# A change to a kernel

A Trainium2 kernel in raw Bass. Each change is traced through the code before it is run; then its result is given, and at the end why.

## The inputs

From the reference program:

~~~python
D_MODEL = 1024
BATCH = 1
SEQ = 256
DEPTH = 1
N_BRANCH = 4
BRANCH_W = D_MODEL // 2
DN_HEADS = 4
DN_DK = BRANCH_W // DN_HEADS
DN_DV = BRANCH_W // DN_HEADS
DN_CHUNK = 64
CONV_W = 4
GM_GROUPS = 4
GM_CH = BRANCH_W // GM_GROUPS
GM_CHUNK = 128
SW_HEADS = 8
SW_KV_HEADS = 2
SW_HD = BRANCH_W // SW_HEADS
SW_WINDOW = 128
SW_BLOCK = 128
MEM_LEN = 256
XM_HEADS = 4
XM_HD = BRANCH_W // XM_HEADS
EPS = 1e-6
NEG_INF = -1e30
IN_SPLITS = [
    3 * BRANCH_W,
    BRANCH_W,
    DN_HEADS,
    DN_HEADS,
    2 * BRANCH_W,
    BRANCH_W,
    SW_HEADS * SW_HD,
    SW_KV_HEADS * SW_HD,
    SW_KV_HEADS * SW_HD,
    BRANCH_W,
    XM_HEADS * XM_HD,
    BRANCH_W,
    N_BRANCH * D_MODEL,
]
D_IN = sum(IN_SPLITS)
DEPTH_2 = 2
N_MIXERS = 2
RMS_EPS = 1e-6
FFN_HIDDEN = 2816
Q_BLOCK = 128
NEG = -1e30
MLA_HEADS = 16
MLA_Q_LORA = 384
MLA_KV_LORA = 256
MLA_NOPE = 64
MLA_ROPE = 32
MLA_V = 64
ROPE_THETA = 10000.0
NSA_HEADS = 16
NSA_GROUPS = 4
NSA_QK = 64
NSA_V = 64
def setup_inputs(seed=0):
    out = dict(first_inputs(seed))
    for name, value in second_inputs(seed + 1).items():
        if name != "x":
            out[name + "_2"] = value
    return out
def setup_inputs(seed=0):
    import zlib
    import numpy as np
    out = dict(_drawn_inputs(seed))
    spreads = {}
    factors = {'norm_mem': 5.956,
     'sinks': 6.086,
     'ffn_norm_a_2': 8.0,
     'mix_norm_2': 8.0,
     'ffn_norm_b_2': 8.0,
     'final_norm_2': 32.648,
     'mla_q_norm_2': 8.0,
     'mla_kv_norm_2': 8.0,
     'nsa_cmp_pos_k_2': 22.44,
     'nsa_cmp_pos_v_2': 30.912,
     'rel_bias_2': 4.884}
    for name, (base, spread) in spreads.items():
        noise = np.random.default_rng([zlib.crc32(name.encode()), seed]).standard_normal(out[name].shape)
        drawn = base * np.exp(spread * noise) if base else spread * noise
        out[name] = __import__('jax').numpy.asarray(drawn.astype(out[name].dtype))
    for name, factor in factors.items():
        out[name] = (out[name] * factor).astype(out[name].dtype)
    return out
~~~

## The kernel

This version passes the check below. Parts that the changes do not touch are left out, as marked.

~~~python
import numpy as np
from contextlib import ExitStack
import concourse.bass as bass
from concourse import mybir
F32 = mybir.dt.float32
F32R = mybir.dt.float32r
ALU = mybir.AluOpType
ACT = mybir.ActivationFunctionType
AX = mybir.AxisListType
P = 128
S = 256
TT = S // P
# ... lines 13 to 15 left out
CW = TW // KC
SLOTS = 3
EPS = 1e-6
NEG = -1e30
# ... lines 20 to 27 left out
NSA_H, NSA_G, NSA_D = 16, 4, 64
NSA_R = NSA_H // NSA_G
CMP_L, CMP_ST = 32, 16
NCMP = (S - CMP_L) // CMP_ST + 1
BUCKETS = 32
PAIRS = TT * DN_H
BRANCH = [3, 1, 2, 0]
FIRST = [[f"gate{BRANCH[0]}{half}{g}" for g in range(2)] for half in range(2)]
FIRST_UP = [f"up{BRANCH[0]}{half}" for half in range(2)]
def plan():
# ... lines 38 to 43 left out
    for n in BRANCH[1:]:
        for half in range(2):
            t += [f"gate{n}{half}0", f"gate{n}{half}1", f"up{n}{half}"]
# ... lines 47 to 60 left out
PLAN = plan()
# ... lines 62 to 66 left out
TILE = {n: i for i, n in enumerate(PLAN)}
# ... lines 68 to 86 left out
for _n, _w in (("ident", 128), ("gains", 128), ("upto", 128), ("before", 128), ("ones", 128), ("causal", 256),
# ... lines 88 to 91 left out
def constants():
# ... lines 93 to 97 left out
    put("ident", (i == j) * 1.0)
# ... lines 99 to 102 left out
    put("causal", np.where(dist >= 0, 0.0, NEG))
# ... lines 104 to 122 left out
    hot = np.zeros((BUCKETS + 1, 2 * S), np.float32)
    hot[bucket, np.arange(2 * S)] = 1.0
    hot[BUCKETS] = dist < 0
    return con, level.reshape(P, LEVELS * P), hot
def lay_out(a):
# ... lines 128 to 146 left out
    def put(name, t):
        stream[TILE[name], :, :t.shape[1]] = t
# ... lines 149 to 160 left out
    for n in range(NBR):
        for h in range(2):
            for g in range(2):
                put(f"gate{n}{h}{g}", cols(w_in, o_g + D * n + 512 * h + CW * g))
            put(f"up{n}{h}", cols(a["w_up"][0, n], 512 * h, 512))
# ... lines 166 to 169 left out
    for f in range(4):
        ab, l = "ab"[f % 2], f // 2
        g, u, d = (a[f"ffn_{ab}_w_{x}_2"][l] for x in ("gate", "up", "down"))
# ... lines 173 to 191 left out
    put("ng", narrow(win_n, 2560, 3 * NSA_H))
# ... lines 193 to 205 left out
    con, level, hot = constants()
# ... lines 207 to 210 left out
    tbl = np.full((BUCKETS + 1, NSA_H), NEG, np.float32)
    tbl[:BUCKETS] = a["rel_bias_2"]
    arrays = {
        "stream": stream, "x": tok(a["x"]), "mem": tok(a["mem"]), "row": row, "con": con,
        "level": level, "hot": hot,
        "spatial": a["spatial_w"][0].transpose(1, 0, 2), "bucket_bias": tbl,
# ... lines 217 to 223 left out
def build(nc, A, out):
    ctx = ExitStack()
    with ctx:
# ... lines 227 to 254 left out
                nc.sbuf_tensor("ytl", [P, NBR, 4, S], F32R) as ytl:
# ... lines 256 to 261 left out
        late = sb("late", [P, 7168])
        ps = [ctx.enter_context(nc.psum_tensor(f"ps{i}", [P, 512], F32)) for i in range(4)]
# ... lines 264 to 266 left out
        line = nc.dram_tensor("bias_by_distance", (NSA_H, 2 * S), F32).ap()
        def carve(memory, sizes, base=0):
            got, at = {}, base
            for name, size in sizes:
                got[name] = memory[:, at:at + size]
                at += size
            assert at <= memory.shape[1], (at, sizes)
            return got
        def c_(name, w):
            return con[:, CON[name]:CON[name] + w]
        ident, upto, before, ones = (c_(n, P) for n in ("ident", "upto", "before", "ones"))
        causal, window = c_("causal", 256), c_("window", 256)
# ... lines 279 to 289 left out
        at_buf = carve(scr, [("s", 1024), ("p", 1024)])
        at_s = [at_buf["s"][:, 0:512], at_buf["s"][:, 512:1024], xs[:, 0, 0:512]]
        at_p = [at_buf["p"][:, 512 * i:512 * i + 512] for i in range(2)]
        xm = carve(scr, [("k", 1024), ("v", 1040), ("q", 1024), ("z", 1024), ("y", 1024)], 2048)
        sw = carve(scr, [("v", 272), ("k", 1024), ("q", 2048), ("z", 1024), ("y", 1024)], 7184)
        gm = carve(scr, [("u", 1024), ("z", 1024), ("v", 1024), ("w", 512), ("wt", 512), ("sq", 1024)], 2048)
        dn = carve(scr, [("cin", 3120), ("cact", 3072), ("tok", 3072), ("kb", 1024), ("rw", 512),
                         ("kt", 1024), ("qt", 1024), ("qgt", 512), ("kd", 512)])
        mg = carve(scr, [("sg", 2048), ("prod", 2048), ("m", 2048), ("o", 2048), ("post", 1024)])
        ff = carve(scr, [("sg", 512), ("h", 512), ("g", 512), ("u", 512)])
        ml = carve(scr, [("buf", 2048), ("q", 4096), ("k", 4096), ("y", 2048), ("v1", 1040)])
        mlc = carve(late, [("rot", 512), ("kr", 512)], 1280)
        mls = carve(late, [("kv", 512), ("kvn", 512), ("diag", 512), ("v0", 1040)], 4352)
        mlb = carve(scr, [("sq", 1280), ("rows", 512)])
        ch_ = yth.rearrange("p n k s -> p (n k) s")[:, 4:9]
        cl_ = ytl.rearrange("p n k s -> p (n k) s")[:, 0:5]
        ns = carve(scr, [("q", 2048), ("qs", 4096), ("ks", 2048), ("bias", 4096), ("xk", 1280),
                         ("gt", 256)])
# ... lines 308 to 314 stand in the diff
                sems[name] = ctx.enter_context(nc.semaphore(name))
            return sems[name]
        raw_here = [s_(f"raw_here{i}") for i in range(SLOTS)]
        w_high, w_low, w_used = s_("w_high"), s_("w_low"), s_("w_used")
# ... lines 319 to 365 left out
        TURNS = {
            "mem": (xs, 8, "mem") + NTM, "pre": (xs, 8, "pre", nth, ntl),
            "ym": (as3(xm["y"], TT), 4, None, yth[:, 0], ytl[:, 0]),
            "yc": (as3(sw["y"], TT), 4, None, yth[:, 2], ytl[:, 2]),
# ... lines 370 to 383 left out
        def pe_turn(pe, name, waits={}):
            src = TURNS[name][0]
            for b, count, chunks in turn_banks(name):
                if b in waits:
                    pe.wait_ge(*waits[b])
                for c in chunks:
                    for t in range(TT):
                        at = 256 * (c - 2 * b) + P * t
                        last = nc.tensor.transpose(turn_bank(name, b)[:, at:at + P], src[:, t, P * c:P * c + P], ident)
                last.then_inc(turned, 1)
        def act_turn(act, name, banks=slice(None)):
            _, _, gain, high_, _ = TURNS[name]
            for b, count, chunks in turn_banks(name)[banks]:
# ... lines 397 to 400 left out
                else:
                    for c in chunks:
                        at = 256 * (c - 2 * b)
                        last = nc.scalar.activation(high_[:, c, :], ps[b][:, at:at + 256], ACT.Copy,
                                                    scale=vcol(gain, c))
# ... lines 406 to 425 left out
        NORM_OF = {"f0": "post", "mx0": "ffn0", "f1": "mla", "f2": "ffn1", "mx1": "ffn2", "f3": "nsa",
# ... lines 427 to 432 left out
        NORMS = ["mem", "pre", "post", "f0", "mx0", "f1", "f2", "mx1", "f3", "final"]
        SCALED = ["pre"]
        LATE = ["f0", "mx0", "f1", "f2", "mx1", "f3"]
        SPREAD = ["mem", "f0", "f1", "f2", "mx1", "f3"]
# ... lines 437 to 444 left out
        MEAN = D ** -0.5
# ... lines 446 to 448 left out
        def act_norm(act, name, tiles=range(TT)):
            src = norm_src.get(name, x)
            for t in tiles:
                if name == "mem":
                    act.wait_ge(mem_here[t], 16)
                if name == "pre":
                    act.wait_ge(x_here, 16)
                if name in NORM_OF:
                    act.wait_ge(x_ready, updated(NORM_OF[name], 2 * t + 1 if name == "f0" else 2 + t))
                nc.scalar.activation(xs[:, t, :], src[:, t, :], ACT.Square,
                                     accum_out=norm_ss[name][:, t:t + 1]).then_inc(norm_sum, 1)
# ... lines 460 to 493 left out
        def pe_norm(pe, name):
            n = SCALED.index(name)
            for t in range(TT):
                pe.wait_ge(norm_scaled, TT * n + t + 1)
                for b, _, chunks in turn_banks(name):
                    for c in chunks:
                        at = 256 * (c - 2 * b) + P * t
                        last = nc.tensor.transpose(ps[b][:, at:at + P], xs[:, t, P * c:P * c + P], ident)
                    if t == TT - 1:
                        last.then_inc(turned, 1)
        LATE_GAIN = {"f0": "fa0", "mx0": "mx0", "f1": "fb0", "f2": "fa1", "mx1": "mx1", "f3": "fb1"}
# ... lines 505 to 515 left out
        def pe_late_turn(pe, name, t, chunks, part):
            pe.wait_ge(x_ready, updated(NORM_OF[name], part))
            for c in chunks:
                ins = nc.tensor.transpose(late_bank(name, c)[:, P * t:P * t + P], x[:, t, P * c:P * c + P], ident)
                if t == TT - 1 and c % 2:
                    ins.then_inc(late_turned, 1)
        def act_late_turn(act, name, chunks):
            for c in chunks:
                if c % 2 == 0:
                    act.wait_ge(late_turned, pair_at(name, c))
                ins = nc.scalar.activation(nth[:, c, :], late_bank(name, c), ACT.Copy, scale=vcol(LATE_GAIN[name], c))
# ... lines 527 to 534 left out
        def pool_late_root(pool, ch, name):
# ... lines 536 to 545 left out
            for t in range(TT):
                nc.gpsimd.tensor_scalar(diag[:, t, :], ident, norm_rs[name][:, t:t + 1], 1.0, ALU.mult, ALU.mult)\
# ... lines 548 to 565 left out
        def split_product(out_, stat, mov, first, last):
            nc.tensor.matmul(out_, stat[0], mov[0], start=first, stop=False, skip_group_check=True)
            nc.tensor.matmul(out_, stat[0], mov[1], start=False, stop=False, skip_group_check=True)
            return nc.tensor.matmul(out_, stat[1], mov[0], start=False, stop=last, skip_group_check=True)
# ... lines 570 to 579 left out
        def by_feature(out_, wt, col, act_, ks, k0=0, pe=None, after=None):
            for k in range(ks):
                turned_chunk(pe, after, k)
                last = split_product(out_, [w[:, k, col:col + P] for w in wt],
                                     [a[:, k0 + k, :] for a in act_], k == 0, k == ks - 1)
# ... lines 585 to 597 left out
        def by_token(out_, wt, col, n, act_, ks, t, k0=0, pe=None, after=None):
            for k in range(ks):
                turned_chunk(pe, after, k)
                last = split_product(out_, [a[:, k0 + k, P * t:P * t + P] for a in act_],
                                     [w[:, k, col:col + n] for w in wt], k == 0, k == ks - 1)
            return last
        NT_ = (nth, ntl)
        def pe_plain(pe, name, kind, after=None, acts=NT_):
            t, out_ = TILE[name], ps[bank_of(name)]
# ... lines 607 to 609 left out
            if kind == "F":
                for j in range(2):
                    last = by_feature(out_[:, S * j:S * j + S], slot(t, KC, CW), P * j, acts, KC, 0, pe,
                                      None if j else after)
            elif kind == "T":
                for j in range(TT):
                    last = by_token(out_[:, CW * j:CW * j + CW], slot(t, KC, CW), 0, CW, acts, KC, j, 0, pe,
                                    None if j else after)
            else:
                last = by_feature(out_[:, 0:S], slot(t, KC, P), 0, NT_, KC)
# ... lines 620 to 626 left out
        def pe_pair(pe, name, j, t, acts=NT_, ks=range(4)):
# ... lines 628 to 630 left out
            weights_here(pe, TILE[name] + j)
            w = slot(TILE[name] + j, 4, 512)
            for k in ks:
# ... lines 634 to 639 left out
        def pe_half(pe, name, kind, j):
            t, out_ = TILE[name], ps[bank_of(name)]
# ... lines 642 to 644 left out
            if kind == "F":
                last = by_feature(out_[:, S * j:S * j + S], slot(t, KC, CW), P * j, NT_, KC)
            else:
                last = by_token(out_[:, CW * j:CW * j + CW], slot(t, KC, CW), 0, CW, NT_, KC, j)
            if j:
                last.then_inc(w_used, 1)
        def pe_first_feature(pe, name, norm):
            t, out_ = TILE[name], ps[bank_of(name)]
# ... lines 653 to 676 left out
        def read_bank(eng, name):
            eng.wait_ge(w_used, TILE[name] + 1)
# ... lines 679 to 766 left out
        def heads_here(eng, y, c):
            if y == "mly":
                eng.wait_ge(at_read, MLA0 + 2 * c + 2)
            else:
                eng.wait_ge(at_weighted, NSA_H // 2 + c + 1)
# ... lines 772 to 794 left out
        def pe_units(pe, first, n, lead, ready, fill=None, y=None):
            def scores(a):
                u = UNITS[a]
                if a >= 2:
                    pe.wait_ge(at_max if u["causal"] and UNITS[a - 2]["causal"] else at_exp, a - 1)
# ... lines 800 to 860 left out
        def act_units(act, first, n, lead, sinks=False, y=None, splits=()):
            for a in range(first, first + n + 3):
# ... lines 863 to 866 left out
                if a < first + n:
# ... lines 868 to 877 left out
                    src = at_s[b] if u["causal"] else ps[a % 2]
                    for t in (1, 0):
                        c = cols_of(u, t)
                        last = nc.scalar.activation(at_s[b][:, c], src[:, c], ACT.Exp,
                                                    scale=-1.0 if u["causal"] else u["scale"],
# ... lines 883 to 891 left out
        def dve_scores(dve, ch, a, sinks):
# ... lines 893 to 896 left out
            if not u["causal"]:
# ... lines 898 to 900 left out
            for t in (1, 0):
                c = cols_of(u, t)
                m = u["mask"] if t == 1 else u["mask"][:, P:2 * P]
                scale = q_negscale[:, t:t + 1] if u["scale"] is None else -u["scale"]
                most = neg_sink[:, a - SW0:a - SW0 + 1] if sinks else 3e38
                last = nc.vector.tensor_tensor_reduce(at_s[b][:, c], ps[a % 2][:, c], m, scale, most, ALU.add, ALU.min,
                                                      at_nm[r][:, t:t + 1])
            last.then_inc(at_max, 1)
        def dve_single_units(dve, ch, first, n, evac, lead, last_loads):
            for a in range(first, first + n + 4):
# ... lines 911 to 922 left out
                if a < first + n:
                    nc.vector.tensor_scalar(at_nm[a % RING], at_mx[a % RING], -UNITS[a]["scale"], None, ALU.mult)\
# ... lines 925 to 976 left out
        def act_step(act, name):
            if TILE[name] + 2 < NT:
                split_high(act, TILE[name] + 2)
        def dve_step(dve, name):
            if TILE[name] + 2 < NT:
                split_low(dve, TILE[name] + 2)
# ... lines 983 to 994 left out
        n_gt = ns["gt"][0:3 * NSA_H]
# ... lines 996 to 1007 left out
        d_sz = late[:, 6144:7168]
# ... lines 1009 to 1075 left out
        def pe_ffn(pe, f, follow=None):
            tb = TILE[f"f{f}g0"]
            n0 = FT * f
            name = f"f{f}"
            def first_gate():
# ... lines 1081 to 1084 left out
                before_ = {"f0": ("out2", "out3"), "f1": ("mlao2", "mlao3"), "f3": ("nsao2", "nsao3")}.get(name)
                j0 = bank_of(before_[0]) - 4 if before_ else 0
                ready = 4
                def narrow_(j, ks):
                    for k in ks:
# ... lines 1090 to 1092 left out
                def wide(j, ks):
                    for k in ks:
# ... lines 1095 to 1118 left out
            def up(t, c, i=None):
# ... lines 1120 to 1137 left out
            def last_down(t, c):
# ... lines 1139 to 1149 left out
                                             [a[:, j, 512 * half:512 * half + 512] for a in w], False, j == 1)
                    if q < 3:
                        last.then_inc(ff_quarter, 1)
                last.then_inc(w_used, 1)
# ... lines 1154 to 1170 stand in the diff
                up(tb + 6, n0 + 2, i)
                down(tb + 7, n0 + 1, i)
            last_down(tb + 3 * FT - 1, n0 + FT - 1)
        def act_ffn(act, f, follow=None):
            tb = TILE[f"f{f}g0"]
# ... lines 1176 to 1191 left out
                if t_down_before is not None:
                    act.wait_ge(w_used, val(t_down_before + 1, by(i, SLOTS)))
                nc.scalar.activation(hth[:, :, :], r3(ff["h"], 2), ACT.Copy).then_inc(ff_hhigh, 1)
            split_high(act, tb + 2)
# ... lines 1196 to 1205 stand in the diff
            rounded(None, n0)
            gate_cross(tb + 2, n0 + 1)
            gated(n0 + 1)
# ... lines 1209 to 1231 left out
            if follow:
                act_late_turn(act, follow, range(4))
                act_norm(act, follow, (0,))
                act_late_turn(act, follow, range(4, KC))
                act_norm(act, follow, (1,))
        def dve_ffn(dve, f, follow=None, tail={}):
            tb = TILE[f"f{f}g0"]
# ... lines 1239 to 1322 left out
        MB = TILE[f"gate{BRANCH[1]}00"] - 6
# ... lines 1324 to 1334 left out
        def pe_out(pe, j, t, ks):
            w, k0 = slot(TILE[f"out{j}"], 4, 512), 4 * (j % 2)
            weights_here(pe, TILE[f"out{j}"])
            for k in ks:
# ... lines 1339 to 1362 left out
        first = [late[:, 2048:3072], dn["tok"][:, 0:1024]]
        def pe_first_gate(pe, half, g):
            t = TILE[FIRST[half][g]]
# ... lines 1366 to 1369 left out
        def pe_first_up(pe, half, b):
            t = TILE[FIRST_UP[half]]
# ... lines 1372 to 1377 left out
        def act_first_gate(act, half, g):
            act.wait_ge(w_used, TILE[FIRST[half][g]] + 1)
            nc.scalar.activation(first[half][:, 512 * g:512 * g + 512], ps[4 + g][:, :], ACT.Sigmoid)\
                .then_inc(mg_sig, 1)
        def dve_first_up(dve, half):
            dve.wait_ge(w_used, TILE[FIRST_UP[half]] + 1)
# ... lines 1384 to 1426 left out
        def uq_here(eng, j, b):
            if b:
                eng.wait_ge(w_used, TILE[f"uq{j}"] + 1)
            else:
                eng.wait_ge(ml_q, j + 1)
        def uk_here(eng, b):
            if b == 3:
                eng.wait_ge(w_used, TILE["uk"] + 1)
# ... lines 1435 to 1443 left out
        (ns_w1, ns_tbl, ns_line, ns_linec, ns_lined, ns_bias, ns_hid, ns_kc, ns_cmpd, ns_vc,
         ns_cs, ns_cm, ns_ce, ns_posed, ns_ct, ns_ctc, ns_co, ns_cy, ns_pos, ns_gt, ns_gate) = (
            s_("ns_" + n) for n in ("w1", "tbl", "line", "linec", "lined", "bias", "hid", "kc",
# ... lines 1447 to 1451 left out
        n_mx, n_sum, n_inv, n_cg = (tiny(TT * NSA_H) for _ in range(4))
# ... lines 1453 to 1456 left out
        sc = xs[:, 0, :].rearrange("p (t h n) -> p t h n", t=TT, h=NSA_H)
        sct = xs[:, 1, :]
        gate3 = n_gate.rearrange("p (t h b) -> p t h b", t=TT, h=NSA_H)
        xx5 = [r3(ns["xk"], NSA_G + 1), r3(nl["xv"], NSA_G + 1)]
        w1s = nl["w1"].rearrange("p (m j f) -> p m j f", m=2, j=CMP_L // 2)
        vcd = r3(nl["vc"], NSA_G)
        nbias = r3(ns["bias"], NSA_H)
        ny = as3(nl["y"], TT)
        BIAS_ROWS = BUCKETS + 1
        def ns_new(q):
            return ns["new"][:, S * (q % 2):S * (q % 2) + S].rearrange("p (u t d) -> p u t d", u=2, t=TT)
# ... lines 1468 to 1475 left out
        def _(sp):
            sp.dma_start(norm_src["mem"][:, 0, :], A["mem"][:, 0, :]).then_inc(mem_here[0], 16)
            sp.dma_start(norm_src["mem"][:, 1, :], A["mem"][:, 1, :]).then_inc(mem_here[1], 16)
            for b in range(4):
                c = slice(512 * b, 512 * b + 512)
                sp.dma_start(raw[0][:, c], A["stream"][0, :, c]).then_inc(raw_here[0] if b == 3 else first_here[b], 16)
            for b, here in enumerate((second_here, raw_here[1])):
                c = slice(1024 * b, 1024 * b + 1024)
                sp.dma_start(raw[1][:, c], A["stream"][1, :, c]).then_inc(here, 16)
            for t in range(2, SLOTS):
                sp.dma_start(raw[t][:], A["stream"][t]).then_inc(raw_here[t], 16)
            for t in range(SLOTS, 2 * SLOTS):
                sp.wait_ge(w_low, t - SLOTS + 1)
                sp.dma_start(raw[t % SLOTS][:], A["stream"][t]).then_inc(raw_here[t % SLOTS], 16)
                if t == SLOTS:
                    sp.dma_start(x[:, :, :], A["x"]).then_inc(x_here, 16)
                    sp.dma_start(con[:, CON["upto"]:NCON], A["con"][:, CON["upto"]:NCON]).then_inc(row_here, 16)
                    sp.dma_start(row[:], A["row"]).then_inc(row_here, 16)
            with sp.Fori(2, (NT - 1) // SLOTS) as i:
                for c in range(SLOTS):
                    tile = sp.snap(i * SLOTS + c)
                    sp.wait_ge(w_low, i * SLOTS + (c - SLOTS + 1))
                    sp.dma_start(raw[c][:], A["stream"][bass.ds(tile, 1)].rearrange("o p w -> (o p) w"))\
# ... lines 1499 to 1501 left out
            sp.dma_start(raw[t % SLOTS][:], A["stream"][t]).then_inc(raw_here[t % SLOTS], 16)
# ... lines 1503 to 1507 left out
        def _(pool):
            ch = Chain(pool, "pool_chain")
            nc.gpsimd.memset(sw["k"], 0.0).then_inc(zeroed, 1)
# ... lines 1511 to 1519 left out
            pool.dma_start(gm["w"], A["spatial"].rearrange("p g q -> p (g q)")).then_inc(gm_loaded, 16)
            pool.dma_start(xs[:, 1, 0:LEVELS * P], A["level"]).then_inc(dn_level, 16)
# ... lines 1522 to 1528 left out
            nc.gpsimd.tensor_tensor(d_rs, d_ms, power, ALU.pow).then_inc(mixer_root, 1)
            pool.wait_ge(dn_osum, 1)
            ch.link(nc.gpsimd.tensor_scalar(d_om, d_os, 1.0 / P, EPS, ALU.mult, ALU.add))
# ... lines 1532 to 1542 stand in the diff
            pool_both_norms(pool, ch, "mx0")
            root_here(pool, "mx0")
            for t in range(TT):
                nc.gpsimd.tensor_scalar(m_diag[:, t, :], ident, norm_rs["mx0"][:, t:t + 1], 1.0, ALU.mult, ALU.mult)\
# ... lines 1547 to 1550 left out
            for t in range(TT):
                nc.gpsimd.tensor_scalar(m_diag[:, TT + t, :], ident, m_rs[:, TT + t:TT + t + 1], 1.0, ALU.mult, ALU.mult)\
                    .then_inc(ml_diag, 1)
            pool.wait_ge(ml_kr, 1)
            pool.dma_start(mk_[64:96, :, :], rep(mlc["kr"][64:96, S:2 * S], MLA_H)).then_inc(ml_krd, 16)
            pool_late_root(pool, ch, "f1")
            pool.wait_ge(x_ready, updated("mla"))
# ... lines 1558 to 1565 stand in the diff
            zeroed_here(pool, "xv")
            pool.wait_ge(ns_w1, 48)
            for m in range(2):
# ... lines 1569 to 1576 stand in the diff
            pool_late_root(pool, ch, "mx1")
            nc.gpsimd.memset(xs[:, 0, :], 0.0).then_inc(zeroed, 1)
            pool.wait_ge(ns_hid, 1)
            for v in ns_v["vs"] + ns_v["vw"]:
                last = nc.gpsimd.memset(v[:, :, NSA_D:NSA_D + 1], 1.0)
            last.then_inc(zeroed, 1)
            pool.wait_ge(ns_cy, 4)
            for q in range(NSA_H):
                pool.wait_ge(at_read, NSA0 + 2 * q + 2)
                if q >= NSA_H // 2:
                    pool.wait_ge(at_weighted, q - NSA_H // 2 + 1)
                yo = pair_of_heads(ny, 2 * q % NSA_H, NSA_D)
                nc.gpsimd.tensor_tensor(yo, yo, ns_new(q), ALU.add).then_inc(at_weighted, 1)
            pool_late_root(pool, ch, "f3")
            pool.dma_start(final_gain, A["final"]).then_inc(mg_post, 16)
# ... lines 1592 to 1595 left out
        def _(act):
            def act_added(act, norm, names):
# ... lines 1598 to 1600 left out
                act_norm(act, norm, (0,))
                act_step(act, names[3])
                act_late_turn(act, norm, range(4, KC))
                act_norm(act, norm, (1,))
            act.dma_start(con[:, 0:CON["upto"]], A["con"][:, 0:CON["upto"]]).then_inc(ident_here, 16)
            act_norm(act, "mem", (0,))
# ... lines 1607 to 1619 left out
            act_norm(act, "mem", (1,))
# ... lines 1621 to 1624 left out
            act_norm(act, "pre")
# ... lines 1626 to 1629 left out
            for t in range(TT):
                if t == 0:
                    half_here(act, "mv0")
                else:
                    act_step(act, "mv1")
                    act.wait_ge(w_used, TILE["mv1"] + 1)
                bank_read(f"mv{t}", nc.scalar.activation(xm_v[t][:, :, 0:P], r3(pair_bank("mv0", t)[:, :], XM_H), ACT.Copy,
                                                         scale=norm_rs["mem"][:, t:t + 1]))
# ... lines 1638 to 1642 left out
            def act_z(name, z):
                act_step(act, f"{name}1")
                act.wait_ge(w_used, TILE[f"{name}1"] + 1)
# ... lines 1646 to 1657 left out
            act.wait_ge(w_used, TILE["swkv"] + 1)
# ... lines 1659 to 1666 left out
            act_z("swz", sw["z"])
            act_units(act, SW0, SW_H, lambda: act_step(act, "gmv0"), sinks=True)
            act_step(act, "gmv1")
            for t in range(TT):
                if t == 0:
                    half_here(act, "gmv0")
                else:
                    act.wait_ge(w_used, TILE["gmv1"] + 1)
# ... lines 1675 to 1693 left out
            for j in range(6):
                name = f"dn{j}"
                act_step(act, name)
                if j == 3:
# ... lines 1698 to 1700 left out
                    ch.link(nc.scalar.activation(d_l, d_az, ACT.Exp, scale=-1.0))
# ... lines 1702 to 1705 left out
                for c in (2 * j, 2 * j + 1):
                    last = nc.scalar.activation(cact[:, c, :], cin[:, c, 0:S], ACT.Copy, scale=vcol("conv", c))
# ... lines 1708 to 1749 left out
            act.wait_ge(w_used, TILE["dnz1"] + 1)
# ... lines 1751 to 1765 left out
            def out_squares(pair_, t):
                nc.scalar.activation(xs[:, t, 512 * pair_:512 * pair_ + 512], ps[OUT_BANKS[2 * pair_ + t]][:, :], ACT.Square,
                                     scale=MEAN, accum_out=part_mean["post"][:, 2 * t + pair_:2 * t + pair_ + 1])\
# ... lines 1769 to 1771 left out
            act.wait_ge(w_used, TILE["out1"] + 1)
# ... lines 1773 to 1775 left out
            half_here(act, "out2")
            out_squares(1, 0)
            act_step(act, "out3")
# ... lines 1779 to 1785 stand in the diff
                act_step(act, name)
                bank = read_bank(act, name)
                for c in (2 * j, 2 * j + 1):
                    src = bank[:, S * (c % 2):S * (c % 2) + S]
                    if c < 3:
                        nc.scalar.activation(ch_[:, c, :], src, ACT.Copy, scale=vcol("qn", c))
                    elif c < 5:
                        nc.scalar.activation(m_kv[:, c - 3, :], src, ACT.Copy, scale=vcol("kvn", c - 3))
# ... lines 1794 to 1826 left out
            def act_nq(j):
                wait_bank(act, f"nq{j}")
                act_high_queries(ns_qs, j, ns["q"][:, 512 * j:512 * j + 512]).then_inc(stack_high, 1)
# ... lines 1830 to 1837 left out
            def act_token_values(name, dst):
                bank = r3(read_bank(act, name), TT)
                for t in range(TT):
                    last = nc.scalar.activation(dst[t][:, :, 0:NSA_D], r3(bank[:, t, :], NSA_G), ACT.Copy,
                                                scale=norm_rs["mx1"][:, t:t + 1])
                bank_read(name, last)
            def act_keys(name, keys):
                wait_bank(act, name)
                act_high_keys(keys, NSA_G, r3(ns["new"], 2)).then_inc(stack_high, 1)
# ... lines 1847 to 1855 left out
            act_keys("nks", ns_ks["ks"])
            for t in range(TT):
                act.wait_ge(ns_cm, t + 1)
                k = min(NCMP, (P * t + P - CMP_L) // CMP_ST + 1)
                nc.scalar.activation(sc[:, t, :, 0:k], sc[:, t, :, 0:k], ACT.Exp, scale=NSA_D ** -0.5)\
# ... lines 1861 to 1866 left out
            act_units(act, NSA0, 2 * NSA_H, act_vw, y="nsy", splits=("nvw", "nsao0"))
            act_added(act, "f3", [f"nsao{j}" for j in range(4)])
            act_ffn(act, 3)
            def final_square(q):
                act.wait_ge(x_ready, updated("ffn3", q))
                nc.scalar.activation(xs[:, q // 2, 512 * (q % 2):512 * (q % 2) + 512], x_quarter(q), ACT.Square, scale=MEAN,
                                     accum_out=part_mean["final"][:, q:q + 1]).then_inc(squared, 1)
            def final_scale(t):
                act.wait_ge(final_weighted, t + 1)
                root_here(act, "final", t)
                nc.scalar.activation(finished(2 * t), finished(2 * t), ACT.Copy, scale=norm_rs["final"][:, t:t + 1])\
# ... lines 1878 to 1886 left out
        def _(dve):
# ... lines 1888 to 1939 left out
            def sw_evac(p, o, inv):
                yo, zo = (pair_of_heads(as3(b, TT), 2 * p - SW0, SW_D) for b in (sw["y"], sw["z"]))
# ... lines 1942 to 2071 left out
            ch.mark(nc.vector.tensor_tensor(r3(d_TT, PAIRS), rep(ident, PAIRS), r3(d_Lms[0], PAIRS), ALU.subtract))
# ... lines 2073 to 2076 left out
            for b in range(2):
                dve.wait_ge(dn_p, b + 1)
                nc.vector.tensor_tensor(r3(d_T[:, 512 * b:512 * b + 512], 4), rep(ident, 4), r3(ps[b][:, :], 4),
# ... lines 2080 to 2151 left out
            dve_late_turn(dve, "f0", range(KC))
# ... lines 2153 to 2206 left out
            def dve_v():
                dve_step(dve, "uk")
                dve.wait_ge(w_used, TILE["uv"] + 1)
                nc.vector.tensor_copy(ml_v_[1][:, 8:16, 0:MLA_V], r3(ps[5][:, :], 8)).then_inc(ml_vd, 1)
            dve_units(dve, ch, MLA0, MLA_H, ml_evac, dve_v, y="mly", splits=("uv",))
            def add_to_x(norm, names):
                def add(half, t):
# ... lines 2214 to 2216 left out
                    else:
                        dve.wait_ge(w_used, TILE[names[2 * half + 1]] + 1)
# ... lines 2219 to 2247 left out
            def low_nq(j):
                dve.wait_ge(stack_high, STACKED + j + 1)
                dve_low_queries(ns_qs, j, ns["q"][:, 512 * j:512 * j + 512]).then_inc(stack_low, 1)
            for j in range(4):
                name = f"nq{j}"
                dve_step(dve, name)
                bank_read(name, nc.vector.tensor_tensor(r3(ns["q"][:, 512 * j:512 * j + 512], 2),
# ... lines 2255 to 2261 left out
            def scaled_keys(name):
                bank_read(name, nc.vector.tensor_tensor(r3(ns["new"], 2), r3(read_bank(dve, name), 2), root_two, ALU.mult))
            def low_keys(n, keys):
                dve.wait_ge(stack_high, STACKED + 4 + 2 + n + 1)
                dve_low_keys(keys, NSA_G, r3(ns["new"], 2)).then_inc(stack_low, 1)
# ... lines 2267 to 2277 left out
            low_keys(0, ns_ks["ks"])
# ... lines 2279 to 2287 left out
            got = ps[7].rearrange("p (t h n) -> p t h n", t=TT, h=NSA_H)
            for t in range(TT):
                c = slice(NSA_H * t, NSA_H * t + NSA_H)
# ... lines 2291 to 2299 left out
            for t in range(TT):
                c = slice(NSA_H * t, NSA_H * t + NSA_H)
# ... lines 2302 to 2313 left out
            for t in range(TT):
                for half in range(2):
# ... lines 2316 to 2318 left out
                    nc.vector.tensor_tensor(
                        ny[:, t, 512 * half:512 * half + 512].rearrange("p (h d) -> p h d", h=8),
                        r3(ps[(2, 3, 6, 7)[n]], 8), bc(n_cg[:, NSA_H * t + h0:NSA_H * t + h0 + 8], 64), ALU.mult)\
# ... lines 2322 to 2324 left out
            def nsa_weigh(p, inv):
                q = p - NSA0 // 2
                h, branch = 2 * q % NSA_H, 1 + 2 * q // NSA_H
                return nc.vector.tensor_tensor(by_unit(n_ag[p % 2]), by_unit(inv),
                                               gate3[:, :, h:h + 2, branch].rearrange("p t u -> p u t"), ALU.mult)
            def nsa_evac(p, o, inv):
# ... lines 2331 to 2333 left out
                return nc.vector.tensor_tensor(ns_new(q), o, spread(n_ag[p % 2], NSA_D), ALU.mult)
            dve_units(dve, ch, NSA0, 2 * NSA_H, nsa_evac, lambda: low_keys(1, ns_ks["kw"]), y="nsy", weigh=nsa_weigh, splits=("nvw",))
# ... lines 2336 to 2344 left out
                                               scalar=norm_rs["final"][:, t:t + 1], in1=final_gain[:, 512:1024],
                                               op0=ALU.mult, op1=ALU.mult).then_inc(norm_scaled, 1)
            dve_ffn(dve, 3, tail={1: lambda: with_gain(0), 2: lambda: with_gain(1)})
            for t in range(TT):
# ... lines 2349 to 2359 stand in the diff
                for b, _, chunks in turn_banks("mem"):
                    for c in chunks:
                        at = 256 * (c - 2 * b) + P * t
# ... lines 2363 to 2369 stand in the diff
                    pe.wait_ge(turn_low, turn_at["mem"] + k // 2 + 1)
                    if k == 6:
                        pe.wait_ge(w_low, 1)
                    else:
                        pe.wait_ge(first_low, k // 2 + 1)
                for j in range(2):
                    last = split_product(out_[:, S * j:S * j + S], [v[:, k, P * j:P * j + P] for v in w],
                                         [a[:, k, :] for a in NTM], k + j == 0, k == KC - 1)
            last.then_inc(w_used, 1)
            w, out_ = slot(1, KC, CW), ps[bank_of("mk1")]
            for k in range(KC):
# ... lines 2381 to 2384 left out
                for j in range(2):
                    last = split_product(out_[:, S * j:S * j + S], [v[:, k, P * j:P * j + P] for v in w],
# ... lines 2387 to 2403 left out
            def pe_swkv(pe):
                t = TILE["swkv"]
# ... lines 2406 to 2423 left out
            for t in range(TT):
                last = nc.tensor.transpose(ps[2][:, P * t:P * t + P], sw_vt[:, P * t:P * t + P], ident)
# ... lines 2426 to 2440 left out
            for g in range(4):
                last = nc.tensor.transpose(pair(ps[0], g), pair(gm["w"], g), ident)
# ... lines 2443 to 2453 left out
            for j in range(6):
                pe_plain(pe, f"dn{j}", "F")
                if j == 0:
                    wait_bank(pe, "ba")
                    for t in range(TT):
                        last = nc.tensor.transpose(ps[3][:, 8 * t:8 * t + 8], d_bat[:, P * t:P * t + P],
                                                   ident[0:2 * DN_H, 0:2 * DN_H])
# ... lines 2461 to 2464 left out
            for j in range(6):
# ... lines 2466 to 2468 left out
                for t in range(TT):
                    for c in range(2):
                        at = 256 * t + P * c
                        last = nc.tensor.transpose(ps[j % 4][:, at:at + P], cact[:, 2 * j + c, P * t:P * t + P], ident)
# ... lines 2473 to 2487 left out
            for n, (src, _, b) in enumerate(DN_TURNS):
# ... lines 2489 to 2494 left out
                for h in range(DN_H):
                    last = nc.tensor.transpose(pair(ps[b], h), src[h], ident)
# ... lines 2497 to 2509 left out
            for l in range(LEVELS):
# ... lines 2511 to 2518 left out
                for b in range(2):
# ... lines 2520 to 2522 left out
                    for n in range(4 * b, 4 * b + 4):
                        last = nc.tensor.matmul(pair(ps[b], n % 4), pair(d_Lms[l % 2], n),
                                                pair(d_T, n) if l else ident, start=True, stop=True)
# ... lines 2526 to 2598 left out
            pe_out(pe, 2, 0, range(4))
            pe_out(pe, 3, 0, range(4)).then_inc(half_done, 1)
            pe_out(pe, 2, 1, range(4)).then_inc(w_used, 1)
            pe_out(pe, 3, 1, range(4)).then_inc(w_used, 1)
# ... lines 2603 to 2611 stand in the diff
            pe_plain(pe, "mlain2", "F")
            wait_bank(pe, "mlain0")
            wait_bank(pe, "mlain1")
            C_ = (ch_, cl_)
            for j in range(4):
                t = TILE[f"uq{j}"]
# ... lines 2618 to 2645 left out
            t = TILE["uk"]
# ... lines 2647 to 2651 left out
            t = TILE["uv"]
# ... lines 2653 to 2655 left out
            def v_part(n, bank):
                return by_token(bank[:, :], slot(TILE["uv"], 2, D), 512 * (n % 2), 512, C_, 2, n // 2, 3)
# ... lines 2658 to 2682 left out
            for t in range(TT):
                last = nc.tensor.transpose(ps[6][:, 48 * t:48 * t + 48], n_gt[:, P * t:P * t + P],
                                           ident[0:48, 0:48])
# ... lines 2686 to 2707 left out
            pe.wait_ge(ns_linec, 1)
            weights_here(pe, TILE["nvs"])
            pe.wait_ge(bank_done[UNIT["nvs"] % 2], plain_free("nvs"))
            w = slot(TILE["nvs"], KC, CW)
            for n in range(TT * KC):
# ... lines 2713 to 2719 left out
                for scored in range(4 * (n // 2), 4 * (n // 2) + 4) if n in (1, 3, 5, 7) else ():
                    tt, c = divmod(scored, NSA_H // 2)
                    at = 256 * tt + 32 * c
                    last = nc.tensor.matmul(r3(ps[7][:, at:at + 32], 2)[:, :, 0:NCMP],
                                            ns["q"][:, S * c + P * tt:S * c + P * tt + P],
# ... lines 2725 to 2728 left out
            for t in range(TT):
# ... lines 2730 to 2732 left out
                for g in range(NSA_G):
                    last = nc.tensor.transpose(pair(ps[t], g), xs[:, 0, 512 * t + P * g:512 * t + P * g + P], ident)
# ... lines 2735 to 2754 left out
            pe_units(pe, NSA0, 2 * NSA_H, window_values, lambda: wait_bank(pe, "nvw"), y="nsy")
# ... lines 2756 to 2758 left out
def kernel(**inputs):
# ... lines 2760 to 2763 left out
    A = {k: nc.dram_tensor(f"in_{k}", v.shape, F32, kind="ExternalInput").ap() for k, v in arrays.items()}
    out = nc.dram_tensor("out", (P, TT, D), F32, kind="ExternalOutput").ap()
    build(nc, A, out)
# ... lines 2767 to 2769 left out
~~~

## The check

Each version is built for the chip and then run in the instruction-level simulator with its race detector on. The run must end, and the outputs must be finite and agree with the reference within bounds. A version can fail by a data race, a semaphore race, a deadlock, NaN or inf, wrong values, a read of memory that it has not written, or a refusal by the build. The simulator fills memory that was never written with NaN and refuses most reads of bytes that still belong to an earlier tile.

## Change 1, to the kernel above

~~~diff
--- before.py
+++ after.py
@@ -308,7 +308,8 @@
         nl = carve(late, [("w1", 4096), ("y", 2048), ("vc", 1024)])
         nl["xv"] = nl["y"][:, 0:1280]
         ns.update(carve(nl["w1"], [("kw", 2048), ("vs", 528), ("vw", 528), ("new", 512)]))
-        nt_ = carve(ns["ks"], [("hot", 512), ("tbl", 16), ("line", 512)])
+        nt_ = carve(late, [("hot", 512), ("tbl", 16)], 2304)
+        nt_["line"] = nt_["hot"]
         sems = {}
         def s_(name):
             if name not in sems:
@@ -1154,17 +1155,12 @@
                 if follow:
                     pe_late_turn(pe, follow, 0, range(4, KC), 2)
             first_gate()
+            if f == 0:
+                pe.wait_ge(ns_linec, 1)
             up(tb + 1, n0)
             pe_late_root(pe, name)
-            if f == 2:
-                pe.wait_ge(ns_tbl, 32)
-                tbl = nt_["tbl"][0:BIAS_ROWS, 0:NSA_H]
-                nc.tensor.matmul(ps[1][0:NSA_H, :], tbl, nt_["hot"][0:BIAS_ROWS, :], start=True, stop=True)\
-                    .then_inc(ns_line, 1)
             gate(tb + 2, n0 + 1)
             up(tb + 3, n0 + 1)
-            if f == 2:
-                pe.wait_ge(ns_linec, 1)
             down(tb + 4, n0, first=True)
             with pe.Fori(0, FT - 2) as i:
                 gate(tb + 5, n0 + 2, i)
@@ -1196,10 +1192,6 @@
             gate_cross(tb, n0)
             split_high(act, tb + 3)
             act_late_root(act, f"f{f}")
-            if f == 2:
-                act.wait_ge(ns_line, 1)
-                nc.scalar.activation(nt_["line"][0:NSA_H, :], ps[1][0:NSA_H, :], ACT.Copy, scale=NSA_D ** 0.5)\
-                    .then_inc(ns_linec, 1)
             up_cross(tb + 1, n0)
             gated(n0)
             split_high(act, tb + 4)
@@ -1532,11 +1524,16 @@
             nc.gpsimd.tensor_tensor(d_or, d_om, power[:, 0:PAIRS], ALU.pow).then_inc(mixer_root, 1)
             pool.wait_ge(turn_low, turn_done("ya"))
             pool.dma_start(mg["post"], A["post"]).then_inc(mg_post, 16)
+            pool.wait_ge(w_used, TILE[f"up{BRANCH[-1]}1"] + 1)
+            pool.dma_start(nt_["hot"][0:BIAS_ROWS, :], A["hot"]).then_inc(ns_tbl, 16)
+            pool.dma_start(nt_["tbl"][0:BIAS_ROWS, :], A["bucket_bias"]).then_inc(ns_tbl, 16)
             for t in range(TT):
                 pool_first_part(pool, ch, "post", t, t + 1)
             for t in range(TT):
                 pool_last_part(pool, ch, "post", t, TT + t + 1)
             pool_late_root(pool, ch, "f0")
+            pool.wait_ge(ns_linec, 1)
+            pool.dma_start(line, nt_["line"][0:NSA_H, :]).then_inc(ns_lined, 16)
             for v in ml_v_:
                 last = nc.gpsimd.memset(v[:, :, MLA_V:MLA_V + 1], 1.0)
             last.then_inc(zeroed, 1)
@@ -1558,8 +1555,6 @@
             pool.dma_start(nl["w1"], A["w1"].rearrange("p m w -> p (m w)")).then_inc(ns_w1, 16)
             pool.dma_start(w2s[:, :, :], A["w2"]).then_inc(ns_w1, 16)
             pool.dma_start(poss[:, :, :], A["pos"]).then_inc(ns_w1, 16)
-            pool.dma_start(nt_["hot"][0:BIAS_ROWS, :], A["hot"]).then_inc(ns_tbl, 16)
-            pool.dma_start(nt_["tbl"][0:BIAS_ROWS, :], A["bucket_bias"]).then_inc(ns_tbl, 16)
             nc.gpsimd.memset(n_kc, 0.0)
             for m in range(2):
                 nc.gpsimd.memset(xx5[m][:, NSA_G, :], 0.0).then_inc(zeroed, 1)
@@ -1569,8 +1564,6 @@
                 nc.gpsimd.tensor_copy(xx5[m][:, NSA_G, 0:CMP_L:2], poss[:, m, :]).then_inc(ns_posed, 1)
             nc.gpsimd.memset(nl["vc"], 0.0).then_inc(zeroed, 1)
             pool_late_root(pool, ch, "f2")
-            pool.wait_ge(ns_linec, 1)
-            pool.dma_start(line, nt_["line"][0:NSA_H, :]).then_inc(ns_lined, 16)
             pool.wait_ge(ns_lined, 16)
             pool.dma_start(nbias, bass.AP(line.tensor, S - P + 1, [[1, P], [2 * S, NSA_H], [1, S]]))\
                 .then_inc(ns_bias, 16)
@@ -1779,7 +1772,11 @@
             act.wait_ge(w_used, TILE["out3"] + 1)
             out_squares(1, 1)
             act_late_turn(act, "f0", range(KC))
-            act_norm(act, "f0")
+            act_norm(act, "f0", (0,))
+            act.wait_ge(ns_line, 1)
+            nc.scalar.activation(nt_["line"][0:NSA_H, :], ps[6][0:NSA_H, :], ACT.Copy, scale=NSA_D ** 0.5)\
+                .then_inc(ns_linec, 1)
+            act_norm(act, "f0", (1,))
             act_ffn(act, 0, "mx0")
             for j in range(3):
                 name = f"mlain{j}"
@@ -2349,11 +2346,11 @@
                 with_root(t)
         @block.tensor
         def _(pe):
-            def pe_idle_products(w, a, n):
+            def pe_idle_products(w, a, n, out_):
                 for _ in range(n):
-                    nc.tensor.matmul(ps[6][:, 0:S], w, a, start=True, stop=True)
+                    nc.tensor.matmul(out_, w, a, start=True, stop=True)
             zeroed_here(pe, "sw_k")
-            pe_idle_products(sw["k"][:, 0:P], sw["k"][:, 256:512], 4)
+            pe_idle_products(sw["k"][:, 0:P], sw["k"][:, 256:512], 4, ps[6][:, 0:S])
             pe.wait_ge(ident_here, 16)
             for t in range(TT):
                 pe.wait_ge(mem_here[t], 16)
@@ -2363,7 +2360,7 @@
                         last = nc.tensor.transpose(ps[b][:, at:at + P], norm_src["mem"][:, t, P * c:P * c + P], ident)
                     if t == TT - 1:
                         last.then_inc(turned, 1)
-            pe_idle_products(sw["k"][:, 0:P], sw["k"][:, 256:512], 3)
+            pe_idle_products(sw["k"][:, 0:P], sw["k"][:, 256:512], 3, ps[6][:, 0:S])
             w, out_ = slot(0, KC, CW), ps[bank_of("mk0")]
             for k in range(KC):
                 if k % 2 == 0:
@@ -2603,9 +2600,12 @@
             pe_late_turn(pe, "f0", 0, range(4), 0)
             pe_late_turn(pe, "f0", 0, range(4, KC), 1)
             wait_bank(pe, "out2")
-            pe_idle_products(ident, causal, 3)
+            pe.wait_ge(ns_tbl, 32)
+            nc.tensor.matmul(ps[6][0:NSA_H, :], nt_["tbl"][0:BIAS_ROWS, 0:NSA_H], nt_["hot"][0:BIAS_ROWS, :], start=True,
+                             stop=True).then_inc(ns_line, 1)
+            pe_idle_products(ident, causal[:, 0:P], 2, ps[3][:, P:2 * P])
             pe_late_turn(pe, "f0", 1, range(4), 2)
-            pe_idle_products(ident, causal, 1)
+            pe_idle_products(ident, causal[:, 0:P], 2, ps[3][:, P:2 * P])
             pe_ffn(pe, 0, "mx0")
             pe_first_feature(pe, "mlain0", "mx0")
             pe_plain(pe, "mlain1", "F")
~~~

### Trace

1. The hunks, in the diff's order.
 - `nt_` moves from `ns["ks"]` to `carve(late, [("hot", 512), ("tbl", 16)], 2304)`, so `hot` is late 2304:2816 and `tbl` is 2816:2832. `line` becomes an alias of `hot`.
 - `pe_ffn`: the bias product on `ps[1]` for f == 2 goes, with its waits `ns_tbl` 32 and `ns_linec` 1. A wait `ns_linec` 1 enters for f == 0 before `up(tb + 1, n0)`.
 - `act_ffn`: the f == 2 copy of `ps[1]` goes, with its `ns_line` wait.
 - Pool: the loads of `hot` and `tbl` move before the "post" norm, behind `w_used >= TILE[up01] + 1`. The store to `line` moves behind `pool_late_root(pool, ch, "f0")`.
 - Pool, NSA part: the old loads, the old `ns_linec` wait and the old store go; `pool.wait_ge(ns_lined, 16)` stays.
 - ACT: the copy `ps[6]` to `nt_["line"]` is put between the two halves of `act_norm("f0")`.
 - PE: `pe_idle_products` takes an output; the bias product goes to `ps[6][0:16, :]`; the later idle products go to `ps[3][:, 128:256]`.

2. Are the operands of the moved product legal? Stationary is `tbl[0:33, 0:16]` and moving is `hot[0:33, 0:512]`, both starting at partition 0. The output is 16 partitions × 512 fp32, exactly one 2 KiB bank. `start=True, stop=True` makes it a one-matmul group. ACT reads PSUM and writes SBUF, which is allowed. `late` is 7168 wide, so 2832 fits.

3. Are `hot` and `tbl` written before PE reads them? Two DMAs each add 16 to `ns_tbl`; PE waits for 32, which only both full completions give. The old loads are removed, so `ns_tbl` ends at 32 as before. Closed by `pe.wait_ge(ns_tbl, 32)`.

4. Does the load of `hot` overwrite live data? `first[0]` is late 2048:3072, written by `act_first_gate` and read for half 0 of branch 3. The load waits for the last `up` tile, branch `BRANCH[-1]` = 0, half 1. That tile comes after three branches, by which time `dve_first_up` must be done. The printed lines make this plausible; the bank waits are left out. `mlc` ends at 1280 + 1024 = 2304 and `mls` starts at 4352, so neither overlaps 2304:2832.

5. Does ACT overwrite `hot` while PE reads it? `act.wait_ge(ns_line, 1)` waits for the increment attached to the matmul itself, so the reads have ended. ACT then writes rows 0:16 of late 2304:2816, and PE never reads `hot` again.

6. Is there a cycle between PE and ACT? PE issues the product, then the t = 1 turns, then `first_gate()`, then waits `ns_linec`. ACT runs `act_late_turn(act, "f0", range(KC))`, which needs the t = 1 turns; the last of these are in `first_gate`, before PE's wait. ACT's `act_norm(act, "f0", (0,))` needs `x_ready` for part 1 of "post". Then `ns_line` is already on its way. Weight tiles of the first gate and up were split by `act_step(act, "out2")`-style steps up to `out3` (TILE + 2), so `first_gate` does not need `act_ffn`. No cycle in the printed lines.

7. Can Pool block? It waits for `ns_linec` after `pool_late_root(pool, ch, "f0")`. ACT's copy precedes `act_norm(..., (1,))`, so whatever that root needs does not depend on Pool's later store. ACT does not wait for anything that Pool does after this `ns_linec` wait before its copy in the printed lines. Closed.

8. Are the PSUM banks safe? The old idle products already wrote `ps[6][:, 0:256]` after `wait_bank(pe, "out2")`. The new product covers columns 256:512 as well, on 16 partitions; the bank's previous reader is released by a line left out. The next writer is held by PE's `ns_linec` wait if it is `up`; the bank names in `first_gate` are left out. `ps[3][:, 128:256]` would be the t = 1 columns of chunk 6 if `late_bank` puts two chunks in each of `ps[0..3]`. Chunks 4 to 7 of t = 1 are turned afterwards, in `first_gate`, and would overwrite them before `late_turned` is raised. The definition of `late_bank` is left out, so nothing further rests on it.

9. Who writes late 2304:2816 after the store to `line` has been issued? Pool now runs:
 `pool.dma_start(line, nt_["line"][0:NSA_H, :]).then_inc(ns_lined, 16)`
 and later
 `pool.wait_ge(x_ready, updated("mla"))`
 `pool.dma_start(nl["w1"], A["w1"]...)`.
 `nl["w1"]` is late 0:4096 on all 128 partitions, which contains 2304:2816 on partitions 0:16. So this DMA writes the bytes that the store reads. In the old code `line` was in `ns["ks"]` (`scr`), outside `w1`, so no order was needed.

10. Does a wait order that pair? The store's completion is `ns_lined` reaching 16. The only printed wait on it is `pool.wait_ge(ns_lined, 16)`, after `pool_late_root(pool, ch, "f2")`, hence after the `w1` load is issued. The waits in between are for roots, `ml_kr` and `x_ready`; `x_ready` counts updates of `x` and says nothing of the store. For comparison, the `mlc["kr"]` store (late 1792:2304, also under `w1`) signals `ml_krd`, and its copy feeds `mk_`, on which the MLA scores and so `x_ready` depend; `line` has no such consumer before NSA. Four lines of Pool's code in that stretch are left out (old 1547 to 1550), between the `m_diag` loops; no shown line suggests `ns_lined` in them.

11. Could the shared Pool queue order the two DMAs? The Trainium skill's DMA page says that nothing orders DMAs across the 16 engines, and that a dependent DMA needs a wait on the first one's completion semaphore. Even its weaker statement, that a later descriptor's completion implies earlier reads ended, holds only within one engine's queue. By the 128-partition map, partition 5 of `w1` is written by engine 8·0 + 1 = 1, while the 16-row store spreads its rows over 16 engines, one each, so a row's read and its overwrite are generally on different engines. Queue order does not close it.

12. Does time close it? The whole of f0 and the MLA stage run between the two, so the bytes would most likely have been read in time and the values would be right. A race detector looks for an ordering edge, not a gap in time, and none is printed. Reading `line` from DRAM is still correctly behind `ns_lined` 16.

13. Weighed: operands, the load, the ACT alias and the waiting order hold. The unordered pair is the Pool store reading late 2304:2816 and the `w1` load writing late 0:4096. The expected failure is a data race reported at the `w1` load, with finite values otherwise. The remaining doubt is whether the detector takes DMAs of one queue as ordered, and the left-out Pool lines.

Verdict before the run: it fails with a data race (chance of passing: 27 in 100).

### Result

The version passed the check. It also gave the right result on a Trainium2 chip.

## Why change 1 passed

A near version failed with a data race:

~~~text
RaceCondition: Single-core race (core 0)
WRITE(ytl) without proper synchronization with prior op READ(late) that updates ns_lined to 16, but this WRITE only waited on ns_lined >= 0. The prior op is SDMA packets on SWDGE queue 0 (qPoolDynamic) engines 0,1,2,3,4,5,6,7,8,9,10,11,12,13,14,15 (#5 on engine 0).
Prior Instruction I-187 :  PL DMACopy wait:S[ns_linec]>=1 out=[dt.float32@bias_by_distance_set:[[512, 16], [1, 512]]] in=[dt.float32@late_set+3072:[[7168, 16], [1, 512]]] queue=qPoolDynamic mode=Copy oob_is_err=True cce_op=AluOpType.bypass single_packet=False ant_dge_precooked=False  update:S[ns_lined]+=16
[cut]
~~~

From that version to this one (the hunks that bear on the fault; 2 others are left out):

~~~diff
--- before.py
+++ after.py
@@ -309,5 +309,5 @@
         nl["xv"] = nl["y"][:, 0:1280]
         ns.update(carve(nl["w1"], [("kw", 2048), ("vs", 528), ("vw", 528), ("new", 512)]))
-        nt_ = carve(late, [("hot", 512), ("tbl", 16)], 3072)
+        nt_ = carve(late, [("hot", 512), ("tbl", 16)], 2304)
         nt_["line"] = nt_["hot"]
         sems = {}
@@ -1525,4 +1525,5 @@
             pool.wait_ge(turn_low, turn_done("ya"))
             pool.dma_start(mg["post"], A["post"]).then_inc(mg_post, 16)
+            pool.wait_ge(w_used, TILE[f"up{BRANCH[-1]}1"] + 1)
             pool.dma_start(nt_["hot"][0:BIAS_ROWS, :], A["hot"]).then_inc(ns_tbl, 16)
             pool.dma_start(nt_["tbl"][0:BIAS_ROWS, :], A["bucket_bias"]).then_inc(ns_tbl, 16)
@@ -2603,7 +2604,7 @@
             nc.tensor.matmul(ps[6][0:NSA_H, :], nt_["tbl"][0:BIAS_ROWS, 0:NSA_H], nt_["hot"][0:BIAS_ROWS, :], start=True,
                              stop=True).then_inc(ns_line, 1)
-            pe_idle_products(ident, causal, 1)
+            pe_idle_products(ident, causal[:, 0:P], 2, ps[3][:, P:2 * P])
             pe_late_turn(pe, "f0", 1, range(4), 2)
-            pe_idle_products(ident, causal, 1)
+            pe_idle_products(ident, causal[:, 0:P], 2, ps[3][:, P:2 * P])
             pe_ffn(pe, 0, "mx0")
             pe_first_feature(pe, "mlain0", "mx0")
~~~

The riskiest move puts `hot`, `tbl` and `line` into `late`. The near version had them at 3072, and its message pairs I-187, the store reading `late_set+3072`, with an unnamed WRITE(ytl) that had waited only on `ns_lined >= 0`. So `late` from 3072 shares bytes with `ytl`. `cl_` is five chunks of 256 there, 1280 words, and `mls` starts at 4352 = 3072 + 1280. The writer is likely a low-part write to `cl_` during `mlain`. At 2304 the 528 words end at 2832, before 3072 and after `mlc`.

The new place lies in `yth[:, 3]`, late 2048:3072, which PE reads up to `up01`, so the load now waits for `w_used` at `up01`. Idle products no longer write `ps[6]` while ACT may read it; they go to `ps[3][:, P:2 * P]`.

The `w1` load still covers 2304:2816. The `mk_` copy with `ml_krd` follows the store on the Pool queue. By the Trainium skill's DMA page, all 16 engines post an SWDGE increment, and it lands after every earlier write of that engine. A full `ml_krd` therefore implies that the store has finished. The MLA scores need `mk_`, and `pool.wait_ge(x_ready, updated("mla"))` precedes `w1`. The consumer's wait is not printed; which edge the detector used is not shown.

The trace in hindsight. Step 10 went wrong. It said that `line` "has no such consumer before NSA" and treated `ml_krd` as evidence for `kr` only. Its clause that `x_ready` "says nothing of the store" falls with it: if the scores wait for `ml_krd`, the "mla" update of `x` comes after the store. But `.then_inc(ml_krd, 16)` sits on a DMA issued after the `line` store, on the same software queue, and the skill's DMA page makes each engine's increment a strongly ordered write behind all its earlier writes. A finished write of the store means that its read is finished.

Step 11 was right that the row and its overwrite may sit on different engines, but it compared the two DMAs directly and skipped the full 16-engine count between them. Step 13 built the verdict on both.

Step 4 checked `mlc` and `mls` but not the `cl_` view of `ytl`; the 4352 base, 1280 words past 3072, hinted at that sharing. Its conclusion for 2304 stands.

The race that steps 9 to 13 named is not a fault in the passing version, by this argument.

To carry over. When a buffer read by a Pool DMA moves under a later load, check whether a full completion count of a later DMA on that software queue is waited for, even indirectly, before the load; also check what other tensors share the new bytes.
